# A change to a kernel

A Trainium2 kernel in raw Bass. Each change is traced through the code before it is run; then its result is given, and at the end why.

## The inputs

From the reference program:

~~~python
D_MODEL = 1024
BATCH = 1
SEQ = 256
DEPTH = 2
CHUNK = 64
Q_BLOCK = 128
HEAD_DIM = 64
N_HEADS_FOX = 6
N_HEADS_SB = 5
N_HEADS_DSA = 5
W_FOX = N_HEADS_FOX * HEAD_DIM
W_SB = N_HEADS_SB * HEAD_DIM
W_DSA = N_HEADS_DSA * HEAD_DIM
KV_LATENT = 128
N_IDX_HEADS = 4
IDX_DIM = 64
TOPK_MAX = 256
ROPE_THETA = 500000.0
ROPE_DIM = HEAD_DIM // 4
D_FF = 2816
N_BRANCH = 3
EPS = 1e-6
D_IN = 3 * W_FOX + N_HEADS_FOX + 3 * W_SB + W_DSA + KV_LATENT + N_IDX_HEADS * IDX_DIM + IDX_DIM + N_IDX_HEADS + N_BRANCH * D_MODEL
SWA_Q_HEADS = 8
SWA_KV_HEADS = 2
SWA_WINDOW = 128
MOBA_HEADS = 8
MOBA_BLOCK = 256
MOBA_TOPK = 3
MOBA_Q_CHUNK = 32
D_FF_2 = 4 * D_MODEL
ROPE_THETA_2 = 10000.0
NORM_EPS = 1e-6
NEG_INF = -1e30
SWA_Q_W = SWA_Q_HEADS * HEAD_DIM
SWA_KV_W = SWA_KV_HEADS * HEAD_DIM
MOBA_W = MOBA_HEADS * HEAD_DIM
IN_SPLITS = [SWA_Q_W, SWA_KV_W, SWA_KV_W, MOBA_W, MOBA_W, MOBA_W, D_MODEL, D_MODEL]
IN_W = int(sum(IN_SPLITS))
_drawn_inputs = setup_inputs
def setup_inputs(seed=0):
    out = dict(first_inputs(seed))
    for name, value in second_inputs(seed + 1).items():
        if name != "x":
            out[name + "_2"] = value
    return out
def setup_inputs(seed=0):
    import zlib
    import numpy as np
    out = dict(_drawn_inputs(seed))
    spreads = {}
    factors = {'g_kv_latent': 7.096,
     'g_idx_k': 3.031,
     'g_ffn2': 4.048,
     'g_final': 2.805,
     'rms_mix_2': 8.0,
     'q_norm_swa_2': 8.0,
     'k_norm_swa_2': 8.0,
     'q_norm_moba_2': 8.0,
     'k_norm_moba_2': 8.0,
     'swa_sinks_2': 8.0}
    for name, (base, spread) in spreads.items():
        noise = np.random.default_rng([zlib.crc32(name.encode()), seed]).standard_normal(out[name].shape)
        drawn = base * np.exp(spread * noise) if base else spread * noise
        out[name] = __import__('jax').numpy.asarray(drawn.astype(out[name].dtype))
    for name, factor in factors.items():
        out[name] = (out[name] * factor).astype(out[name].dtype)
    return out
~~~

## The kernel

This version passes the check below. Parts that the changes do not touch are left out, as marked.

~~~python
from contextlib import ExitStack
import numpy as np
import concourse.bass as bass
from concourse import mybir
ALU = mybir.AluOpType
ACT = mybir.ActivationFunctionType
AX = mybir.AxisListType
F32 = mybir.dt.float32
F32R = mybir.dt.float32r
I32 = mybir.dt.int32
P = 128
SEQ, D, LAYERS = 256, 1024, 2
NT = SEQ // P
KD = D // P
HD = 64
EPS = 1e-6
SCALE = HD ** -0.5
# ... lines 18 to 23 left out
FOX, SB, DSA, IDX = 6, 5, 5, 4
# ... lines 25 to 56 left out
ADA, MOD = 384, 6 * KD
ADA_CHUNKS = 6 * D // ADA // 2
ADA_ROWS = 6 * D // 2 // SEQ
# ... lines 60 to 64 left out
class LayerSems:
    def __init__(self, sem, parity):
        def one(name):
            return sem(f"{name}_{parity}")
# ... lines 69 to 72 left out
        self.low_copied = one("low_products_copied")
        self.up_added = one("up_sums_added")
        self.act_ready = one("act_ready")
        self.gated_ready = one("gated_ready")
        self.x_ready = one("x_ready")
        self.guess_ready = one("guess_ready")
# ... lines 79 to 84 stand in the diff
        self.proj_copied = one("proj_copied")
        self.scores_ready = one("scores_ready")
        self.scores_taken = one("scores_taken")
        self.max_ready = one("max_ready")
        self.probs_ready = one("probs_ready")
        self.abs_ready = one("abs_ready")
# ... lines 91 to 116 left out
        self.mod_ready = one("mod_ready")
# ... lines 118 to 138 left out
class Count:
# ... lines 140 to 149 left out
    def also(self, ins):
        ins.then_inc(self.sem, 1)
        self.n += 1
def feed_forward_steps(eng, tiles, step, chain=None):
# ... lines 154 to 156 left out
    before = chain.n if chain else 0
# ... lines 158 to 165 left out
        chain.loop = None
        chain.n = before + per * turns
# ... lines 168 to 198 left out
def build(nc, a):
    with ExitStack() as ctx:
# ... lines 201 to 217 left out
        small = put("small", [P, 64])
        ms = put("mean_squares", [P, 64])
        rs0 = put("rsqrt_guess", [P, 64])
        rt = put("rsqrt_temp", [P, 64])
        rstd = put("rstd", [P, 64])
# ... lines 223 to 226 left out
        half_ms = put("half_mean_squares", [P, NT])
        mod_raw = put("modulation_sums", [P, LAYERS * MOD])
        mod = put("modulation_columns", [P, MOD])
        ncol = put("norm_columns", [P, 2 * KD])
# ... lines 231 to 236 left out
        xn = put("x_normed", [P, NT, D], F32, mid)
# ... lines 238 to 284 left out
        gtb = put("residual_gain", [P, D], F32, end2)
        gfin = put("final_gain", [P, D], F32, max(end1, end2 + 4096))
# ... lines 287 to 307 left out
        final_gain_in, out_done = sem("final_gain_in"), sem("out_done")
# ... lines 309 to 311 left out
        layer_at = [0]
        def enter_layer(k):
            layer_at[0] = k
        def now():
            return sets[layer_at[0] % 2]
# ... lines 317 to 333 left out
        def _(sp):
            sp.dma_start(csilu[:, :], a["c"]).then_inc(small_in, 16)
            sp.dma_start(small[:, 0:NT].bitcast(I32), a["positions"]).then_inc(small_in, 16)
# ... lines 337 to 340 left out
            def late_constants():
                sp.dma_start(consts[:, P:C_ROPE], a["consts"][:, P:C_ROPE]).then_inc(consts_in, 16)
                sp.dma_start(gfin[:, :], a["g_final"]).then_inc(final_gain_in, 16)
# ... lines 344 to 376 left out
            for t in range(NT):
                for h in range(2):
                    sp.wait_ge(now().x_ready, 9 + 2 * t + h)
# ... lines 380 to 383 left out
        def _(pool):
# ... lines 385 to 421 left out
            for k in range(2 * LAYERS):
# ... lines 423 to 430 left out
                if blk == 1:
                    pool.wait_ge(now().scale_ready, 2 * (2 * NT) + 1)
                    ada_loads(l, 1)
                    turn_modulation(2 * l)
        def await_next_layer(eng, n0):
            if n0 and 0 < layer_at[0] < 2 * LAYERS - 1:
                eng.wait_ge(layer_open, layer_at[0])
# ... lines 438 to 453 left out
        TURNED = {1: lambda i: (tt1[:, i, :], SCALE if i >= 4 else 1.0),
# ... lines 455 to 461 left out
        def _(pe):
# ... lines 463 to 492 left out
            def norm(ada=None, before=0, behind=0):
                n = state["norms"] = state.get("norms", 0) + 1
                if ada:
                    ada[0]()
                hold(1, before)
                for t in range(NT):
                    pe.wait_ge(now().scale_ready, 2 * (NT * (n - 1) + t) + 1)
                    for k in (0, 4, 1, 5, 2, 6, 3, 7):
                        if k == 2:
                            pe.wait_ge(now().scale_ready, 2 * (NT * (n - 1) + t) + 2)
                        c = (k // 4) * SEQ + t * P
                        m = pe.transpose(ps[:, NORM_BANK + k % 4, c:c + P], xn[:, t, k * P:(k + 1) * P], ident)
                        if t == NT - 1 and k >= 4:
                            m.then_inc(now().turned, 1)
                hold(1, behind)
                state["h_waited"] = 0
                state["ada_copied"] = ada[1] if ada else None
# ... lines 510 to 585 left out
            def project_turned(l, blk, walk, count, copied_before):
                for g in range(count):
                    bank = (g + copied_before) % ROW_BANKS
                    pe.wait_ge(now().proj_copied, g + copied_before + 1 - ROW_BANKS)
                    for k in range(KD):
                        n, kind, _, _ = walk.tiles[g * KD + k]
                        need_h(k)
                        cols = (2, 1)[kind]
# ... lines 594 to 825 left out
            for blk in (1, 2):
                for l in range(LAYERS):
                    enter_layer(LAYERS * (blk - 1) + l)
                    state.clear()
                    if blk == 1:
                        norm(ada, behind=0 if l else 14)
                        feed_forward(l, 1, 0, FF1, 2)
                        norm(ada_rows(l, 0))
# ... lines 834 to 836 left out
                        pe.wait_ge(params_in[layer_at[0] % 2], 16 * (layer_at[0] // 2 + 1))
# ... lines 838 to 840 left out
                        norm(before=4)
                        feed_forward(l, 1, FF1 + 22, FF1, 2)
                        ada = ada_rows(l, FF1 + 22)
                    else:
                        norm(ada, before=10 if l else 20, behind=2)
# ... lines 846 to 853 left out
                        norm(before=8, behind=1)
                        feed_forward(l, 2, 18, FF2, 1, {1: lambda: spread_gain(2, 3), 2: lambda: spread_gain(3, 4)})
        @block.scalar
        def _(act):
# ... lines 858 to 860 left out
            def seen(s, name, k=1):
                state[name] = state.get(name, 0) + k
                act.wait_ge(s, state[name])
            def split_high(l, blk, kind, n, p=None, j=None, n0=None):
# ... lines 865 to 877 left out
                if j is None and n < 2 and layer_at[0]:
                    last = SL[1 if layer_at[0] <= LAYERS else 2]
# ... lines 880 to 885 left out
            def row_guesses(first=False):
                def square(t, h):
                    if not first:
                        seen(now().x_ready, "x")
                    c = slice(h * 512, (h + 1) * 512)
                    return act.activation(xn[:, t, c], x[:, t, c], ACT.Square, accum_out=ms[:, 2 * t + h:2 * t + h + 1])
                for t in range(NT):
                    if first:
                        act.wait_ge(x_in[t], 16)
                    chain(square(t, 0))
                    chain.also(act.activation(half_ms[:, t:t + 1], ms[:, 2 * t:2 * t + 1], ACT.Identity,
                                              scale=1.0 / D, bias=eps))
                    square(t, 1).then_inc(now().squares_ready, 1)
                    seen(now().squares_ready, "squares")
                    act.wait_ge(now().act_chain, chain.value())
# ... lines 901 to 910 stand in the diff
                    src = ps[:, NORM_BANK + k % 4, (k // 4) * SEQ:(k // 4 + 1) * SEQ]
                    if k < 4:
                        seen(now().turned, "turned")
                    if shifts is None:
                        if k >= 4:
                            act.wait_ge(now().hlo_ready, before + k - 3)
                        act.activation(hhi[:, k, :], src, ACT.Identity, scale=cols(k)).then_inc(now().hhi_ready, 1)
                    else:
                        if k >= 4 and k % 2 == 0:
                            act.wait_ge(now().hlo_ready, before + k - 2)
                        act.activation(modulated[:, (k // 2) % 2, k % 2, :], src, ACT.Identity, scale=cols(k),
                                       bias=shifts(k)).then_inc(now().hhi_ready, 1)
                if after:
                    after()
            def next_layer_high(n):
                k = layer_at[0]
                if k + 1 < 2 * LAYERS:
                    enter_layer(k + 1)
                    split_high((k + 1) % LAYERS, (k + 1) // LAYERS + 1, 0, n)
                    enter_layer(k)
# ... lines 931 to 937 stand in the diff
                    act.wait_ge(now().used[0], j + (n0 + 1))
                    if i is None and j == tiles - 2:
                        await_next_layer(act, n0)
                    closing = i is None and j == tiles - 1
                    if not closing:
                        act.activation(up_low[:, p, 0:gates, :], ps[:, gates * p:gates * (p + 1), SEQ:2 * SEQ],
                                       ACT.Copy).then_inc(now().low_copied, 1)
                    elif gates == 2:
                        act.activation(ex[:, p, :], ps[:, 2 * p, 0:SEQ], ACT.Tanh, scale=0.5).then_inc(now().act_ready, 1)
                    else:
                        act.activation(ex[:, p, :], ps[:, p, 0:SEQ], ACT.Relu).then_inc(now().act_ready, 1)
                    if gates == 2 and not closing:
                        act.wait_ge(now().up_added, j + (e0 + 1))
                        act.activation(ex[:, p, :], up_sum[:, p, 0, :], ACT.Tanh, scale=0.5).then_inc(now().act_ready, 1)
# ... lines 952 to 966 left out
                if layer_at[0] == 0 and n0 == 0:
# ... lines 968 to 974 left out
            def copy_projection(mark, out, src, scale):
                sem_, val = mark
                act.wait_ge({"a": now().used[0], "b": now().used[1], "g": now().group_done}[sem_], val)
                act.activation(out, src, ACT.Copy, scale=scale).then_inc(now().proj_copied, 1)
            def project_turned(l, blk, n0, groups_before):
                w = Walk(SL[blk], n0, 2, KD, groups_before)
                for g in range(QK_EARLY):
                    s, m = g // 3, g % 3
                    if m == 0:
                        split_high(l, blk, 1, n0 + s + 1)
                        if s == 1:
                            token_rsqrt(4)
# ... lines 987 to 1017 left out
            def item_softmax(blk, items, tick):
# ... lines 1019 to 1021 left out
                if kind in ("fox", "dsa", "swa", "moba"):
                    e = count_upto(items, tick, lambda k: k in ("fox", "dsa", "swa", "moba"))
                    act.wait_ge(now().max_ready, e)
                    if kind == "swa":
                        chain.also(act.activation(sinkexp[:, tick, :], rowmax[:, tick, :], ACT.Exp,
                                                  bias=pr()[:, P2_SINK + h:P2_SINK + h + 1]))
                    chain.also(act.activation(s[:, 0:P], s[:, 0:P], ACT.Exp, bias=rowmax[:, tick, 0:1],
                                              accum_out=rowsum[:, tick, 0:1]))
                    act.activation(s[:, P:3 * P], s[:, P:3 * P], ACT.Exp, bias=rowmax[:, tick, 1:2],
                                   accum_out=rowsum[:, tick, 1:2]).then_inc(now().probs_ready, 1)
            def stick_exp(items, tick):
                if 0 <= tick < len(items) and items[tick] and items[tick][0] == "sb":
                    act.wait_ge(now().stick_ready, count_upto(items, tick, lambda k: k == "sb"))
                    s = sm[:, tick % SLOTS, :]
                    act.activation(s, s, ACT.Exp).then_inc(now().probs_ready, 1)
            def item_early(blk, items, tick):
                kind, h = items[tick]
                bank = SCORE_BANKS[tick % 2]
                if kind == "sb":
# ... lines 1041 to 1043 left out
                    act.activation(aux[:, tick % 2, :], aux[:, tick % 2, :], ACT.Ln, bias=1.0).then_inc(now().log_ready, 1)
                elif kind in ("ckv", "kv", "turn", "idx"):
                    e = count_upto(items, tick, lambda k: k in ("ckv", "kv", "turn", "idx"))
                    act.wait_ge(now().prep_ready, e)
                    if kind == "ckv":
                        chain.also(act.activation(frow[:, :], ps[:, bank, SEQ:2 * SEQ], ACT.Copy))
                        act.activation(kvt[:, :], ps[:, bank, 0:SEQ], ACT.Identity,
                                       scale=pr()[:, P1_GKV:P1_GKV + 1]).then_inc(now().prep_copied, 1)
# ... lines 1052 to 1058 left out
                    else:
                        todo = TURNS[blk][h]
                        for q, (i, _, w) in enumerate(todo):
                            dst, scale = TURNED[blk](i)
                            m = act.activation(dst[0:w, :], ps[0:w, bank, (i % 2) * SEQ:(i % 2 + 1) * SEQ], ACT.Copy,
                                               scale=scale)
# ... lines 1065 to 1074 left out
            def gate_tile(blk, walk, g):
# ... lines 1076 to 1078 left out
                if g < late:
                    out, scale = qk1[:, g // 3, g % 3, :], SCALE if g < 3 else 1.0
                else:
                    out, scale = (g1 if blk == 1 else g2)[:, g - late, :], 1.0
                act.activation(out, ps[:, g % 2, 0:SEQ], ACT.Copy, scale=scale).then_inc(now().gate_copied, 1)
            def gate_tanh(blk, f):
# ... lines 1085 to 1087 left out
                act.activation(g, g, ACT.Tanh, scale=0.5).then_inc(now().gates_ready, 1)
# ... lines 1089 to 1104 left out
            def token_exp_log():
                act.wait_ge(now().tok_ask, 1)
                chain(act.activation(fsp[:, 1, :, :], fsp[:, 1, :, :], ACT.Exp, scale=-1.0))
                act.activation(fsp[:, 1, :, :], fsp[:, 1, :, :], ACT.Ln, bias=1.0).then_inc(now().tok_answer, 1)
            def token_rsqrt(width):
                seen(now().ms_ready, "ms")
                rsqrt(width, 1.0)
            TOKEN_WORK_ACT = {1: {},
                              2: {0: lambda: token_rsqrt(32)}}
            def turn_y(blk, tiles):
                for i in range(0, tiles, 2):
                    w = min(2, tiles - i)
                    seen(now().y_turned, "y_turned")
                    act.activation(yhi[:, i:i + w, :].rearrange("p a b -> p (a b)"), ps[:, (i // 2) % 4, 0:w * SEQ],
                                   ACT.Copy, scale=0.5).then_inc(now().yhi_ready, 1)
# ... lines 1120 to 1152 left out
            def gain_row(bank, h):
                seen(now().spread, "spread")
                act.activation(gtb[:, h * 512:(h + 1) * 512], ps[:, bank, :], ACT.Copy).then_inc(now().gain_copied, 1)
# ... lines 1156 to 1158 left out
            act.activation(small[:, 16:24], csilu[:, :], ACT.Exp, scale=-1.0).then_inc(setup_chain, 1)
            for blk in (1, 2):
                for l in range(LAYERS):
                    enter_layer(LAYERS * (blk - 1) + l)
                    state.clear()
                    chain.sem, chain.n = now().act_chain, 0
                    first = blk == 1 and l == 0
                    starts = dict(between=(lambda: split_high(l, blk, 0, 0)) if first else None,
                                  after=lambda: (split_high(l, blk, 0, 1) if first else None, split_high(l, blk, 1, 0)))
                    if blk == 1:
                        act.wait_ge(params_in[layer_at[0] % 2], 16 * (layer_at[0] // 2 + 1))
                        norm(lambda k: pr()[:, P1_G + k:P1_G + k + 1], first=l == 0, **starts)
                        feed_forward(l, 1, 0, FF1, 2)
                        norm(lambda k: pr()[:, P1_G + 8 + k:P1_G + 9 + k])
                        project_rows(l, 1, FF1, 2, 0)
                        done_groups = project_turned(l, 1, FF1 + 4, 4)
                        w = Walk(SLOTS1, FILL1, FILL_SLOTS1, KD, done_groups)
                        ticks(l, 1, schedule1(), QK_LATE + 24, w, FILL1)
                        turn_y(1, YT1)
                        up_and_out(l, 1, FF1 + 16)
                        norm(lambda k: pr()[:, P1_G + 16 + k:P1_G + 17 + k], after=lambda: split_high(l, 1, 0, FF1 + 23))
# ... lines 1180 to 1189 stand in the diff
                        gain_row(7, 1)
                        w = Walk(SLOTS2, 6, 6, KD, 6)
                        ticks(l, 2, schedule2(), 16, w, 6)
                        turn_y(2, YT2)
                        up_and_out(l, 2, 12)
                        norm(lambda k: ncol[:, KD + k:KD + k + 1], lambda k: mod[:, 24 + k:25 + k],
                             after=lambda: split_high(l, 2, 0, 19))
                        feed_forward(l, 2, 18, FF2, 1, {1: lambda: gain_row(2, 0), 2: lambda: gain_row(3, 1)})
        @block.vector
        def _(dve):
# ... lines 1200 to 1202 left out
            def seen(s, name, k=1):
                state[name] = state.get(name, 0) + k
                dve.wait_ge(s, state[name])
            def split_low(l, blk, kind, n, p=None, j=None, n0=None):
                slots = SL[blk]
                if j is None:
                    if n >= len(slots) or not slots[n][kind]:
                        return
                    p, width, count = n % 2, slots[n][kind] * P, parts_before(slots, kind, n + 1)
                else:
                    width, count = slots[n0][kind] * P, j + (parts_before(slots, kind, n0) + 1)
                dve.wait_ge(now().hi_ready[kind], count)
                dve.tensor_tensor(wlo[kind][:, p, 0:width], raw[kind][:, p, 0:width],
                                  whi[kind][:, p, 0:width].bitcast(F32), ALU.subtract).then_inc(lo_ready[kind], 1)
            def newton(width, scale):
                seen(now().guess_ready, "guess")
                w = slice(0, width)
                chain(dve.tensor_scalar(ms[:, w], ms[:, w], scale, EPS, ALU.mult, ALU.add))
                chain(dve.tensor_tensor(rt[:, w], rs0[:, w], ms[:, w], ALU.mult))
                chain(dve.scalar_tensor_tensor(rt[:, w], rt[:, w], -0.5, rs0[:, w], ALU.mult, ALU.mult))
                chain(dve.scalar_tensor_tensor(rstd[:, w], rt[:, w], 1.5, rs0[:, w], ALU.add, ALU.mult))
            def row_factor(t):
                c = slice(t, t + 1)
                total = ms[:, 8 + t:9 + t]
                seen(now().squares_ready, "squares")
                chain(dve.scalar_tensor_tensor(total, ms[:, 2 * t + 1:2 * t + 2], 1.0 / D, half_ms[:, c],
                                               ALU.mult, ALU.add))
                chain(dve.tensor_scalar(total, total, -0.5, None, ALU.mult))
# ... lines 1231 to 1246 stand in the diff
                                          ALU.mult).then_inc(now().scale_ready, 2)
                        continue
                    halves = [v[:, t, :].rearrange("p (a b) -> p a b", a=2) for v in (xn, x)]
                    for c in (slice(0, D // 4), slice(D // 4, D // 2)):
                        dve.tensor_scalar(halves[0][:, :, c], halves[1][:, :, c], rstd[:, t:t + 1], None,
                                          ALU.mult).then_inc(now().scale_ready, 1)
                if between:
                    between()
                if cols:
                    for k in range(KD):
                        seen(now().hhi_ready, "hhi")
                        src = ps[:, NORM_BANK + k % 4, (k // 4) * SEQ:(k // 4 + 1) * SEQ]
                        dve.scalar_tensor_tensor(hlo[:, k, :], src, cols(k), hhi[:, k, :].bitcast(F32), ALU.mult,
                                                 ALU.subtract).then_inc(now().hlo_ready, 1)
                else:
                    for k, end in ((0, 1), (1, 2), (2, 4), (4, 6), (6, 8)):
                        seen(now().hhi_ready, "hhi", end - k)
                        both = modulated[:, (k // 2) % 2, k % 2:k % 2 + end - k, :]
                        chain(dve.tensor_copy(hhi[:, k:end, :], both))
                        dve.tensor_tensor(hlo[:, k:end, :], both, hhi[:, k:end, :].bitcast(F32),
                                          ALU.subtract).then_inc(now().hlo_ready, end - k)
                if after:
                    after()
            def next_layer(work, *args):
                k = layer_at[0]
                if k + 1 < 2 * LAYERS:
                    enter_layer(k + 1)
                    work((k + 1) % LAYERS, (k + 1) // LAYERS + 1, *args)
                    enter_layer(k)
            def feed_forward(l, blk, n0, tiles, gates, extra={}):
# ... lines 1277 to 1280 left out
                def step(j, p, turn):
                    gated = fa if gates == 2 or p == 0 else fq
                    closing = turn is None and j == tiles - 1
                    if gates == 2:
# ... lines 1285 to 1291 left out
                        def ada_part(k):
# ... lines 1293 to 1298 left out
                            else:
                                m = dve.scalar_tensor_tensor(acc, w, cs, acc, ALU.mult, ALU.add)
                            if k < 3:
                                chain.also(m)
# ... lines 1303 to 1310 left out
                        else:
                            gate, up = up_sum[:, p, 0, :], up_sum[:, p, 1, :]
                            dve.wait_ge(now().low_copied, j + (s0 + 1))
                            dve.tensor_tensor(up_sum[:, p, :, :], ps[:, 2 * p:2 * p + 2, 0:SEQ], up_low[:, p, :, :],
                                              ALU.add).then_inc(now().up_added, 1)
# ... lines 1316 to 1319 left out
                        chain.also(dve.scalar_tensor_tensor(fq[:, :], ex[:, p, :], 1.0, gate, ALU.add, ALU.mult))
                        dve.wait_ge(now().dve_chain, chain.value())
                        chain.also(dve.tensor_tensor(fa[:, :], up, fq[:, :], ALU.mult))
# ... lines 1323 to 1327 left out
                        chain.also(dve.tensor_copy(ghi[:, p, :], gated[:, :]))
# ... lines 1329 to 1344 left out
                    else:
                        dve.wait_ge(now().low_copied, j + (s0 + 1))
                        chain(dve.tensor_tensor(up_sum[:, p, 0, :], ps[:, p, 0:SEQ], up_low[:, p, 0, :], ALU.add))
# ... lines 1348 to 1352 left out
                    if turn is None and n0 + j < FF1 - 1 or turn is None and n0:
                        split_low(l, blk, 0, n0 + j + 2)
                        split_low(l, blk, 1, n0 + j + 1)
                    elif turn is None:
                        pass
                    else:
                        split_low(l, blk, 0, None, p, j + 2, n0)
                        split_low(l, blk, 1, None, 1 - p, j + 1, n0)
                    if turn is None and j in extra:
                        extra[j]()
                    if n0 and turn is None and j == tiles - 3:
# ... lines 1364 to 1369 stand in the diff
                state["ffn"] = e0 + tiles
                closing = n0 > 0 and layer_at[0] < 2 * LAYERS - 1
                out_ready = last_layer_sems().x_ready if closing else now().x_ready
                for t in range(NT):
                    for h in range(2):
                        sum_complete(t, h, now().used[1], parts_before(SL[blk], 1, n0 + tiles))
                        c = slice(h * 512, (h + 1) * 512)
                        if blk == 1:
                            dve.scalar_tensor_tensor(x[:, t, c], ps[:, 4 + 2 * t + h, :], 0.25, x[:, t, c],
                                                     ALU.mult, ALU.add).then_inc(out_ready, 1)
                        else:
                            if t == 0 and h == 0:
                                seen(now().gain_copied, "gain", 2)
# ... lines 1383 to 1388 left out
            def sum_complete(t, h, last_sem, last_value):
                if (t, h) == (NT - 1, 1):
                    dve.wait_ge(last_sem, last_value)
                else:
                    seen(now().sums_ready, "sums")
            def gained_residual(t, h, out_ready):
                c = slice(h * 512, (h + 1) * 512)
                chain(dve.tensor_tensor(xn[:, t, c], ps[:, 4 + 2 * t + h, :], gtb[:, c], ALU.mult))
                dve.tensor_tensor(x[:, t, c], x[:, t, c], xn[:, t, c], ALU.add).then_inc(out_ready, 1)
            def gain_diagonals(g0, h):
                if h:
                    seen(now().spread, "spread", 2 if g0 != 16 else 1)
                cols = mod[:, g0 + 4 * h:g0 + 4 * h + 4]
                dve.tensor_tensor(diag[:, :, :], ident.unsqueeze(1).broadcast_to([P, 4, P]),
                                  cols.unsqueeze(2).broadcast_to([P, 4, P]), ALU.mult).then_inc(now().diag_ready, 1)
            def row_splits(l, blk, n0, pair):
                n = n0 + 2 * pair
                split_low(l, blk, 1, n + 1)
                split_low(l, blk, 0, n + 2)
                split_low(l, blk, 0, n + 3)
                split_low(l, blk, 1, n + 2)
            def projections1(l):
                chain.also(dve.memset(y1[:, :, 384 + SB * HD:768], 0.0))
                chain.also(dve.memset(y1[:, :, 768 + DSA * HD:YT1 * P], 0.0))
                row_splits(l, 1, FF1, 0)
                row_splits(l, 1, FF1, 1)
                split_low(l, 1, 1, FF1 + 5)
                tokens1()
                split_low(l, 1, 0, FF1 + 6)
                split_low(l, 1, 1, FF1 + 6)
                tokens1_forget()
                tokens1_index()
                split_low(l, 1, 0, FF1 + 7)
# ... lines 1422 to 1430 left out
            def item_early(blk, items, tick):
# ... lines 1432 to 1434 left out
                if kind in HEADS:
# ... lines 1436 to 1442 left out
                    if kind == "sb":
                        dve.tensor_tensor(s, ps[:, bank, 0:384], m, ALU.add).then_inc(now().scores_taken, 1)
# ... lines 1445 to 1449 left out
                    dve.tensor_tensor_reduce(s[:, P:3 * P], ps[:, bank, P:3 * P], m[:, P:3 * P], 1.0, PICKED,
                                             ALU.add, ALU.max, rowmax[:, tick, 1:2]).then_inc(now().scores_taken, 1)
# ... lines 1452 to 1536 left out
            def tokens1():
# ... lines 1538 to 1545 left out
                dve.tensor_scalar(ms[:, 2:4], ms[:, 2:4], 1.0 / HD, None, ALU.mult).then_inc(now().ms_ready, 1)
                bias = pr()[:, P1_BF:P1_BF + FOX].unsqueeze(1).broadcast_to([P, NT, FOX])
# ... lines 1548 to 1588 left out
            def tokens2_squares(c0, heads, copied):
# ... lines 1590 to 1595 left out
                dve.tensor_scalar(ms[:, 0:NT * heads], ms[:, 0:NT * heads], 1.0 / HD, None,
                                  ALU.mult).then_inc(now().ms_ready, 1)
# ... lines 1598 to 1640 left out
            def turn_y(first, tiles):
                for i in range(first, tiles, 2):
                    w = min(2, tiles - i)
                    seen(now().yhi_ready, "yhi")
# ... lines 1645 to 1648 left out
            def merge(l, blk, walk, n0, branches, gt):
                g = g1 if blk == 1 else g2
                split_low(l, blk, 0, n0 + 1)
                splits = [(k, n0 + i + d) for i in range(6) for k, d in ((1, 1), (0, 2))][:-2]
                def split_until(slot):
                    while splits and splits[0][1] <= slot + 1:
                        split_low(l, blk, *splits.pop(0))
# ... lines 1656 to 1659 left out
                for f in range(KD):
# ... lines 1661 to 1670 left out
                    dve.scalar_tensor_tensor(
# ... lines 1672 to 1674 left out
                        ALU.add, ALU.mult).then_inc(now().up_taken, 1)
# ... lines 1676 to 1678 left out
                    if branches == 3:
                        chain(dve.tensor_tensor(mt[:, 0, :], mt[:, 0, :], mt[:, 1, :], ALU.add))
                    dve.tensor_tensor(msum[:, f % 2, :], mt[:, 0, :], mt[:, branches - 1, :],
                                      ALU.add).then_inc(now().merged_sum, 1)
                    if f == KD - 1:
                        merged_low(f)
                    if splits[0][1] <= last_slot + 1:
                        split_low(l, blk, *splits.pop(0))
                while splits:
                    split_low(l, blk, *splits.pop(0))
                if gt:
                    seen(now().gain_copied, "gain", 2)
                for t in range(NT):
                    for h in range(2):
                        sum_complete(t, h, now().used[0], parts_before(SL[blk], 0, n0 + 6))
                        c = slice(h * 512, (h + 1) * 512)
                        if gt:
                            gained_residual(t, h, now().x_ready)
                        else:
                            dve.tensor_tensor(x[:, t, c], ps[:, 4 + 2 * t + h, :], x[:, t, c],
                                              ALU.add).then_inc(now().x_ready, 1)
            def modulation_columns(l, blk):
                dve.wait_ge(params_in[layer_at[0] % 2], 16 * (layer_at[0] // 2 + 1))
                dve.wait_ge(mod_in, 32 * (l + 1))
                chain(dve.tensor_tensor(mod[:, :], mod_raw[:, bass.ds(l * MOD, MOD)],
                                        pr()[:, P2_BADA:P2_BADA + MOD], ALU.add))
                chain(dve.tensor_scalar(small[:, 32:40], pr()[:, P2_SINK:P2_SINK + SWA], -1.0, None, ALU.mult))
                chain(dve.scalar_tensor_tensor(ncol[:, 0:KD], mod[:, 8:16], 1.0, pr()[:, P2_G:P2_G + 8],
                                               ALU.add, ALU.mult))
                dve.scalar_tensor_tensor(ncol[:, KD:2 * KD], mod[:, 32:40], 1.0, pr()[:, P2_G + 8:P2_G + 16],
                                         ALU.add, ALU.mult).then_inc(now().mod_ready, 1)
# ... lines 1710 to 1715 stand in the diff
            own(dve.tensor_copy(pick_row[:, :], flags))
            dve.wait_ge(small_in, 32)
            own(dve.tensor_copy(small[:, 4:4 + NT], small[:, 0:NT].bitcast(I32)))
            dve.memset(small[:, 61:62], 0.0).then_inc(setup_chain, 1)
            dve.wait_ge(setup_chain, 2)
            own(dve.tensor_scalar(small[:, 16:24], small[:, 16:24], 1.0, None, ALU.add))
            own(dve.reciprocal(small[:, 16:24], small[:, 16:24]))
            own(dve.tensor_tensor(csilu[:, :], csilu[:, :], small[:, 16:24], ALU.mult))
            dve.wait_ge(rope_in, 16)
            k_, tmp = angle_temp[:, 0, :, :, :], angle_temp[:, 1, :, :, :]
            for t in range(NT):
                own(dve.tensor_scalar(rope2[:, t, :, :],
                                      consts[:, C_INVF:C_INVF + ROPE2].unsqueeze(1).broadcast_to([P, 2, ROPE2]),
                                      small[:, 4 + t:5 + t], None, ALU.mult))
            for i, quarter in ((0, 0.25), (1, 0.0)):
                own(dve.tensor_scalar(k_[:, :, i, :], rope2[:, :, i, :], 1.0 / (2 * np.pi), quarter,
                                      ALU.mult, ALU.add))
            own(dve.tensor_scalar(k_, k_, 12582912.0, None, ALU.add))
            own(dve.tensor_scalar(k_, k_, 12582912.0, None, ALU.subtract))
            for part in TWO_PI:
                own(dve.tensor_scalar(tmp, k_, part, None, ALU.mult))
                own(dve.tensor_tensor(rope2[:, :, :, :], rope2[:, :, :, :], tmp, ALU.subtract))
            own(dve.tensor_scalar(rope2[:, :, 0, :], rope2[:, :, 0, :], 0.5 * np.pi, None, ALU.add))
            dve.tensor_scalar(rope2[:, :, :, :], rope2[:, :, :, :], 3.1415925, -3.1415925, ALU.min,
                              ALU.max).then_inc(angles_ready, 1)
            pending_ada = None
            for blk in (1, 2):
                for l in range(LAYERS):
                    enter_layer(LAYERS * (blk - 1) + l)
# ... lines 1745 to 1755 stand in the diff
                        norm(g, between=None if l else (lambda: split_low(l, blk, 0, 0)), after=first_splits)
                        feed_forward(l, 1, 0, FF1, 2)
                        norm(lambda k: g(8 + k), after=lambda: (keep_ada(l, 0, now()), split_low(l, 1, 1, FF1),
                                                                       split_low(l, 1, 0, FF1 + 1)))
                        dve.wait_ge(consts_in, 16)
                        projections1(l)
                        ticks(l, 1, schedule1(), QK_LATE + 24, FILL1)
                        turn_y(Y_EARLY, YT1)
                        merge(l, 1, Walk(SLOTS1, FF1 + 16, 3, YT1, G_AT[1]), FF1 + 16, 3, False)
                        norm(lambda k: g(16 + k), after=lambda: (split_low(l, 1, 0, FF1 + 23), split_low(l, 1, 1, FF1 + 22)))
                        feed_forward(l, 1, FF1 + 22, FF1, 2)
                        pending_ada = (l, 1, now())
# ... lines 1768 to 1776 stand in the diff
                        turn_y(Y_EARLY, YT2)
                        merge(l, 2, Walk(SLOTS2, 12, 3, YT2, G_AT[2]), 12, 2, True)
                        norm(after=lambda: (split_low(l, 2, 0, 19), split_low(l, 2, 1, 18)))
                        feed_forward(l, 2, 18, FF2, 1, {0: lambda: gain_diagonals(40, 0),
                                                        1: lambda: gain_diagonals(40, 1)})
def lay_out(inputs):
    a = {}
    def tiles(w, cols):
        n_l, k, n = w.shape
        return w.reshape(n_l, k // P, P, n // cols, cols).transpose(0, 3, 2, 1, 4)
    def pad(w, rows=None, cols=None):
        out = np.zeros((w.shape[0], rows or w.shape[1], cols or w.shape[2]), w.dtype)
# ... lines 1789 to 1800 left out
    for name, gu, down in (("w1_ffn_a", "w_ffn1_gu", "w_ffn1_down"), ("w1_ffn_b", "w_ffn2_gu", "w_ffn2_down")):
        t = as_tiles(inputs[gu])
        both = np.concatenate([t[:, :FF1], t[:, FF1:]], axis=2)
        a[name + "_a"] = both.transpose(0, 1, 3, 2, 4).reshape(LAYERS, FF1, P, 16 * P)
        a[name + "_b"] = inputs[down].reshape(LAYERS, FF1, P, D)
    t = as_tiles(inputs["w_up_2"])
    a["w2_ffn_a"] = t.transpose(0, 1, 3, 2, 4).reshape(LAYERS, FF2, P, 8 * P)
    a["w2_ffn_b"] = inputs["w_down_2"].reshape(LAYERS, FF2, P, D)
    w, at, cut = inputs["w_in"], 0, {}
    for key, n in (("qa", 384), ("ka", 384), ("va", 384), ("fa", FOX), ("qb", 320), ("kb", 320), ("vb", 320),
                   ("qc", 320), ("ckv", 128), ("qi", 256), ("ki", 64), ("wi", IDX), ("gates", 3 * D)):
# ... lines 1812 to 1814 left out
    slots = [pad(np.concatenate([cut[k] for k in g], axis=2), cols=384) for g in groups]
# ... lines 1816 to 1825 left out
    parts("w1_late", as_tiles(np.concatenate(slots[4:6], axis=2)).reshape(LAYERS, 48, P, P), 2)
    for k in range(2):
        a["w1_proj_" + "ab"[k]] = np.concatenate([in_rows[k], in_turned[k], a.pop("w1_late_" + "ab"[k])], axis=1)
    g = as_tiles(cut["gates"]).reshape(LAYERS, 3, KD, KD, P, P).transpose(0, 2, 1, 3, 4, 5)
    parts("w1_gate", g.reshape(LAYERS, 192, P, P), 8)
    up = np.concatenate([pad(inputs["w_up_fox"], rows=384), pad(inputs["w_up_sb"], rows=384),
                         pad(inputs["w_up_dsa"], rows=384)], axis=1)
    parts("w1_up", as_tiles(up).reshape(LAYERS, 72, P, P), 3)
    def out_parts(name, w):
        parts(name, w.reshape(LAYERS, KD, P, KD, P).transpose(0, 1, 3, 2, 4).reshape(LAYERS, 64, P, P), 3)
# ... lines 1836 to 1839 left out
    g = as_tiles(w[:, :, W_IN2:]).reshape(LAYERS, 2, KD, KD, P, P).transpose(0, 2, 1, 3, 4, 5)
    parts("w2_gate", g.reshape(LAYERS, 128, P, P), 6)
    up = np.concatenate([inputs["w_o_swa_2"], inputs["w_o_moba_2"]], axis=1)
    parts("w2_up", as_tiles(up).reshape(LAYERS, 64, P, P), 3)
    a["w2_ada"] = tiles(inputs["w_ada_2"], ADA).reshape(LAYERS, 2 * ADA_CHUNKS, P, 2, KD // 2, ADA).transpose(
        0, 1, 3, 2, 4, 5)
    def cols(v):
# ... lines 1847 to 1897 left out
~~~

## The check

Each version is built for the chip and then run in the instruction-level simulator with its race detector on. The run must end, and the outputs must be finite and agree with the reference within bounds. A version can fail by a data race, a semaphore race, a deadlock, NaN or inf, wrong values, a read of memory that it has not written, or a refusal by the build. The simulator fills memory that was never written with NaN and refuses most reads of bytes that still belong to an earlier tile. The race detector takes semaphore waits and drains, with what follows from them, as order. Queue order serves between TensorE's matmuls and transposes, except in the row-tile case below; on another engine it does not order a compute instruction's write after an earlier compute instruction's read, whatever the distance. It also counts as data races, when nothing orders them, two engines on one PSUM bank and 32-partition quadrant, reads included; two matmuls from different row tiles of one tiling mode into one bank and quadrant; and two Pool instructions in which different Q7 cores both read or both write the same 16 partitions, the cores being counted from each operand's start partition. A wait on an engine's compute instruction covers its earlier compute instructions. Most reads of SBUF or PSUM bytes last written under another tensor's name are refused, padding included.

## Change 1, to the kernel above

~~~diff
--- before.py
+++ after.py
@@ -79,6 +79,7 @@
         self.scale_ready = one("scale_ready")
         self.ms_ready = one("ms_ready")
         self.squares_ready = one("squares_ready")
+        self.row_squares = one("row_squares")
         self.turned = one("turned")
         self.hhi_ready = one("hhi_ready")
         self.hlo_ready = one("hlo_ready")
@@ -901,10 +902,27 @@
                     chain(act.activation(rs0[:, t:t + 1], ms[:, 2 * t + 1:2 * t + 2], ACT.Ln, scale=1.0 / D,
                                          bias=half_ms[:, t:t + 1]))
                     act.activation(rs0[:, t:t + 1], rs0[:, t:t + 1], ACT.Exp, scale=-0.5).then_inc(now().guess_ready, 1)
-            def norm(cols, shifts=None, between=None, after=None, first=False):
+            def joint_guesses():
+                for t in range(NT):
+                    for h in range(2):
+                        seen(now().x_ready, "x")
+                        c = slice(h * 512, (h + 1) * 512)
+                        act.activation(xn[:, t, c], x[:, t, c], ACT.Square,
+                                       accum_out=ms[:, 2 * t + h:2 * t + h + 1]).then_inc(now().row_squares, 1)
+                    act.wait_ge(now().row_squares, 2 * t + 2)
+                    act.activation(half_ms[:, t:t + 1], ms[:, 2 * t:2 * t + 1], ACT.Identity, scale=EPS / D,
+                                   bias=eps_squared).then_inc(now().squares_ready, 1)
+                for t in range(NT):
+                    seen(now().ms_ready, "ms")
+                    chain(act.activation(rs0[:, t:t + 1], ms[:, 8 + t:9 + t], ACT.Ln))
+                    act.activation(rs0[:, t:t + 1], rs0[:, t:t + 1], ACT.Exp, scale=-0.5).then_inc(now().guess_ready, 1)
+            def norm(cols, shifts=None, between=None, after=None, first=False, joint=False):
                 before = KD * state.get("norms", 0)
                 state["norms"] = state.get("norms", 0) + 1
-                row_guesses(first)
+                if joint:
+                    joint_guesses()
+                else:
+                    row_guesses(first)
                 if between:
                     between()
                 for k in range(KD):
@@ -931,7 +949,7 @@
             def rsqrt(width, scale):
                 chain(act.activation(rs0[:, 0:width], ms[:, 0:width], ACT.Ln, scale=scale, bias=eps))
                 act.activation(rs0[:, 0:width], rs0[:, 0:width], ACT.Exp, scale=-0.5).then_inc(now().guess_ready, 1)
-            eps = small[:, 60:61]
+            eps, eps_squared = small[:, 60:61], small[:, 62:63]
             def feed_forward(l, blk, n0, tiles, gates, extra={}):
                 e0 = tiles - 1 if blk == 1 and n0 else 0
                 def step(j, p, i):
@@ -1180,10 +1198,10 @@
                         feed_forward(l, 1, FF1 + 22, FF1, 2)
                     else:
                         act.wait_ge(params_in[layer_at[0] % 2], 16 * (layer_at[0] // 2 + 1))
+                        norm(lambda k: ncol[:, k:k + 1], lambda k: mod[:, k:k + 1],
+                             between=lambda: act.wait_ge(now().mod_ready, 1), after=starts["after"], joint=l == 0)
                         if l == 0:
-                            row_guesses()
-                        norm(lambda k: ncol[:, k:k + 1], lambda k: mod[:, k:k + 1],
-                             between=lambda: act.wait_ge(now().mod_ready, 1), after=starts["after"])
+                            token_rsqrt(NT)
                         project_rows(l, 2, 0, 2, 0, {1: lambda: token_rsqrt(20)})
                         gain_row(6, 0)
                         project_rows(l, 2, 4, 1, 2)
@@ -1231,16 +1249,53 @@
                 seen(now().guess_ready, "guess")
                 chain(dve.scalar_tensor_tensor(rt[:, c], rs0[:, c], total, rs0[:, c], ALU.mult, ALU.mult))
                 chain(dve.scalar_tensor_tensor(rstd[:, c], rt[:, c], 1.5, rs0[:, c], ALU.add, ALU.mult))
+            def joint_factor(t):
+                total, part = ms[:, 8 + t:9 + t], ms[:, 10 + t:11 + t]
+                for h in range(2):
+                    c = slice(h * 512, (h + 1) * 512)
+                    s = ms[:, 4 + 2 * t + h:5 + 2 * t + h]
+                    if h:
+                        seen(now().squares_ready, "squares")
+                        chain(dve.scalar_tensor_tensor(part, ms[:, 4 + 2 * t:5 + 2 * t], 1.0 / D, half_ms[:, t:t + 1],
+                                                       ALU.mult, ALU.add))
+                    dve.wait_ge(now().row_squares, 2 * t + h + 1)
+                    chain(dve.tensor_tensor_reduce(xn[:, t, c], xn[:, t, c], gtb[:, c], 1.0, 0.0, ALU.mult, ALU.add, s))
+                chain(dve.scalar_tensor_tensor(part, ms[:, 2 * t + 1:2 * t + 2], EPS / D, part, ALU.mult, ALU.add))
+                dve.scalar_tensor_tensor(total, s, 1.0 / D, part, ALU.mult, ALU.add).then_inc(now().ms_ready, 1)
+            def joint_scale(t):
+                c = slice(t, t + 1)
+                total = ms[:, 8 + t:9 + t]
+                dve.wait_ge(now().ms_ready, t + 1)
+                seen(now().guess_ready, "guess")
+                chain(dve.tensor_scalar(total, total, -0.5, None, ALU.mult))
+                chain(dve.scalar_tensor_tensor(rt[:, c], rs0[:, c], total, rs0[:, c], ALU.mult, ALU.mult))
+                chain(dve.scalar_tensor_tensor(rstd[:, c], rt[:, c], 1.5, rs0[:, c], ALU.add, ALU.mult))
+            def joint_norm():
+                for t in range(NT):
+                    joint_factor(t)
+                for t in range(NT):
+                    joint_scale(t)
+                    if t < NT - 1:
+                        dve.scalar_tensor_tensor(xn[:, t, :], x[:, t, :], rstd[:, t:t + 1], gfin[:, :], ALU.mult,
+                                                 ALU.mult).then_inc(now().scale_ready, 2)
+                        continue
+                    halves = [v.rearrange("p (a b) -> p a b", a=2) for v in (xn[:, t, :], x[:, t, :], gfin[:, :])]
+                    for c in (slice(0, D // 4), slice(D // 4, D // 2)):
+                        dve.scalar_tensor_tensor(halves[0][:, :, c], halves[1][:, :, c], rstd[:, t:t + 1],
+                                                 halves[2][:, :, c], ALU.mult, ALU.mult).then_inc(now().scale_ready, 1)
+            def final_mean_squares():
+                chain(dve.tensor_reduce(rt[:, 0:NT], ms[:, 0:2 * NT].rearrange("p (t h) -> p t h", h=2), AX.X, ALU.add))
+                dve.tensor_scalar(ms[:, 0:NT], rt[:, 0:NT], 1.0 / D, None, ALU.mult).then_inc(now().ms_ready, 1)
+                dve.wait_ge(now().ms_ready, NT + 1)
             def final_norm():
-                dve.wait_ge(final_gain_in, 16)
+                newton(NT, 1.0)
                 for t in range(NT):
-                    row_factor(t)
-                    for h in range(2):
-                        c = slice(h * 512, (h + 1) * 512)
-                        dve.scalar_tensor_tensor(x[:, t, c], x[:, t, c], rstd[:, t:t + 1], gfin[:, c],
-                                                 ALU.mult, ALU.mult).then_inc(now().x_ready, 1)
-            def norm(cols=None, between=None, after=None):
-                for t in range(NT):
+                    chain.also(dve.scalar_tensor_tensor(x[:, t, :], x[:, t, :], rstd[:, t:t + 1], gfin[:, :],
+                                                        ALU.mult, ALU.mult))
+            def norm(cols=None, between=None, after=None, joint=False):
+                if joint:
+                    joint_norm()
+                for t in (() if joint else range(NT)):
                     row_factor(t)
                     if t < NT - 1:
                         dve.tensor_scalar(xn[:, t, :], x[:, t, :], rstd[:, t:t + 1], None,
@@ -1364,6 +1419,9 @@
                         await_next_layer(dve, n0)
                         if layer_at[0] >= LAYERS - 1:
                             next_layer(modulation_columns)
+                        if layer_at[0] == LAYERS - 1:
+                            dve.wait_ge(final_gain_in, 16)
+                            chain.also(dve.tensor_tensor(gtb[:, :], gfin[:, :], gfin[:, :], ALU.mult))
                     if n0 and turn is None and j == (tiles - 2 if gates == 2 else tiles - 1):
                         next_layer(split_low, 0, 0)
                 feed_forward_steps(dve, tiles, step, chain)
@@ -1710,6 +1768,7 @@
                 dve.wait_ge(now().mod_ready, 1)
             own = Count(dve, setup_vector)
             own(dve.memset(small[:, 60:61], EPS))
+            own(dve.memset(small[:, 62:63], EPS * EPS))
             flags = rowsum[:, :, :].rearrange("p a b -> p (a b)")[:, 0:2 * ADA_ROWS - 1]
             own(dve.memset(flags, 0.0))
             own(dve.memset(flags[:, ADA_ROWS - 1:ADA_ROWS], 1.0))
@@ -1745,11 +1804,14 @@
                     state.clear()
                     chain.sem, chain.n = now().dve_chain, 0
                     def first_splits(ada=pending_ada):
-                        if blk == 1 or l:
-                            split_low(l, blk, 0, 1)
+                        if blk == 2 and l == 0:
+                            final_mean_squares()
+                        split_low(l, blk, 0, 1)
                         if ada:
                             keep_ada(*ada)
                         split_low(l, blk, 1, 0)
+                        if blk == 2 and l == 0:
+                            final_norm()
                     pending_ada = None
                     if blk == 1:
                         g = lambda k: pr()[:, P1_G + k:P1_G + k + 1]
@@ -1768,9 +1830,7 @@
                     else:
                         if l == 0:
                             dve.wait_ge(tables_ready, 1)
-                            final_norm()
-                            split_low(l, blk, 0, 1)
-                        norm(after=first_splits)
+                        norm(after=first_splits, joint=l == 0)
                         gain_diagonals(16, 0)
                         projections2(l)
                         ticks(l, 2, schedule2(), 16, 6)
~~~

### Trace

1. Hunks in order.
 - Semaphore set: `row_squares` is added per parity.
 - ACT: `joint_guesses` is added. It uses xn, ms[0:4], half_ms, ms[8:10] and rs0, with x_ready, row_squares, squares_ready, ms_ready and guess_ready. `norm` gains `joint`.
 - ACT: `eps_squared` is small[:, 62:63].
 - ACT block 2, l == 0: the separate `row_guesses()` goes. `joint=l == 0` and a later `token_rsqrt(NT)` come in.
 - DVE: `joint_factor`, `joint_scale`, `joint_norm` and `final_mean_squares` are added and `final_norm` is rewritten (ms[0:12], half_ms, rs0, rt, rstd, xn, gtb, gfin, x).
 - DVE feed-forward tail: in layer 1, gtb = gfin².
 - DVE setup: memset of small[:, 62:63].
 - DVE `first_splits`: `split_low(l, blk, 0, 1)` now always runs here, and the final norm is placed around the splits.
 - DVE block 2: the old `final_norm()` and its early split go.

2. Arithmetic. Let S1 be the sum of x² and S2 the sum of x²g². Two norms in sequence give the factor (S2/D + EPS·(S1/D + EPS))^-0.5. `half_ms` holds ms[2t]·EPS/D + EPS². `part` adds ms[4+2t]/D, then ms[2t+1]·EPS/D, and `total` adds s/D. All terms are present once, so the formula holds. The scaling then multiplies x by rstd and gfin, which is what the two norms produce.

3. Does the removal of four `x_ready` increments starve a waiter? Layer 2 receives four from layer 1's closing feed-forward and four from its merge. ACT takes 1 to 4 in `joint_guesses` and 5 to 8 in the second norm. The output wait `9 + 2 * t + h` matches layer 3, which gets 4 + 4 + 4. The counts meet.

4. `row_squares`, `ms_ready` and `guess_ready` in layer 2. ACT raises row_squares to 4, and DVE waits for 1, 2, 3, 4. DVE raises ms_ready to 1 and 2, and ACT's `seen` waits for 1 and 2. `final_mean_squares` makes it 3, which `token_rsqrt(NT)` takes as its third. guess_ready reaches 1, 2, 3, and DVE takes 1 and 2 in `joint_scale` and 3 in `newton`. The counts agree, and no wait points forward into work queued behind it.

5. ms columns: squares in 0 to 3, weighted sums in 4 to 7, totals in 8 and 9, parts in 10 and 11. They are disjoint. Each sum is written under `chain(...)` before its read. `final_mean_squares` overwrites ms[0:2] only after squares_ready 2, which follows ACT's reads, and after its own chained reduce.

6. Can `final_norm` write x while an earlier `joint_scale` still reads it on DVE? Queue order does not settle this. `joint_scale` raises scale_ready to 2, 3, 4. PE waits for 4 before the k = 2 transpose of t = 1, its later `turned` increments reach ACT, and DVE takes all eight hhi_ready before `after()`. That chain of waits orders the write after the reads. The merge's later read of x follows chain waits that count `chain.also`.

7. gtb. DVE writes it in layer 1 at j == tiles - 3, after `dve.wait_ge(final_gain_in, 16)`. The later wait on `chain.value()` in that feed-forward covers the write. ACT's `gain_row(6, 0)` overwrites gtb after ms_ready 3, which follows all four weighted reduces.

8. small column 62 is memset in setup, under that name, far ahead of ACT's read in layer 2. `tensor_tensor_reduce` uses the argument order of its existing call, and its operands are float SBUF tensors over all partitions.

9. The moved `split_low(l, blk, 0, 1)` takes the position it already has when l is 1, after the norm. DVE's hi_ready counts are unchanged because the order within kind 0 stays slot 0, then slot 1.

10. `squares_ready` on ACT. In `joint_guesses` the Identity activation does `.then_inc(now().squares_ready, 1)` for t = 0 and 1, so layer 2's semaphore reaches 2. The function waits on `row_squares` and never calls `seen(now().squares_ready, "squares")`, so ACT's `state["squares"]` remains unset. DVE does call `seen` in `joint_factor`, so its own count is 2.

11. Does that matter later? Layer 2's second norm, after `up_and_out(l, 2, 12)`, has joint False and runs `row_guesses`. `state.clear()` runs only at a layer's start, and both norms belong to layer 2 and the same semaphore. At t = 0:
 - `chain(square(t, 0))` and `chain.also(...)` for half_ms.
 - `square(t, 1).then_inc(now().squares_ready, 1)` raises the semaphore from 2 to 3 on completion.
 - `seen(now().squares_ready, "squares")` asks for 1, already met.
 - `act.wait_ge(now().act_chain, chain.value())` covers the instructions up to half_ms, issued before `square(t, 1)`.
 - Ln then reads `ms[:, 2 * t + 1:2 * t + 2]`, the accumulator output of `square(t, 1)`.

 At t = 1 the wait asks for 2 while its own square brings 4. It is met early as well.

12. Is there another order between that square and the Ln? No wait stands between the act_chain wait and `chain(act.activation(rs0...Ln`. Both are on ACT. The Trainium skill's VectorE page reports a ScalarE accumulator output read stale by the next op that used it as its scale operand, with no semaphore between. Here it is the main input, but the lack of ordering is the same. In the base kernel `row_guesses` ran twice and kept the state in step, so the wait really covered the square. The change breaks that pairing.

13. DVE's `row_factor` in that norm asks for 3 and 4, which is correct, so the fault lies on ACT alone. The increments of squares_ready are all from ACT, with the first two long complete, so this is not an ambiguous semaphore but a missing order on data.

14. Forecast: in the second norm of block 2, layer 0, Ln reads ms[:, 1] (then ms[:, 3]) unordered with the Square that accumulates it, on every schedule. Any numeric effect would be secondary, because Newton's step starts from the guess. No deadlock or build refusal shows in the printed lines, so a data race on ms is expected first.

Verdict before the run: it fails with a data race (chance of passing: 5 in 100).

### Result

The version failed with a data race.

~~~text
RaceCondition: Single-core race (core 0)
READ(mean_squares_61) without proper synchronization with prior op WRITE(mean_squares_61) which is Activation instruction #1002, but this READ is only synchronized with Activation instructions through #1001.
Prior Instruction I-12153 : ACT Activation wait:S[x_ready_0]>=6 out=[dt.float32@x_normed_77_set+512:[[2048, 128], [1, 512]], dt.float32@mean_squares_61_set+1:[[64, 128], [1, 1]]] in=[dt.float32@residual_55_set+512:[[2048, 128], [1, 512]], 0, 1, 0] func=ActivationFunctionType.Square  update:S[squares_ready_0]++1
Current Instruction I-12156 : ACT Activation wait:S[act_chain_0]>=38 out=[dt.float32@rsqrt_guess_62_set:[[64, 128], [1, 1]]] in=[dt.float32@mean_squares_61_set+1:[[64, 128], [1, 1]], dt.float32@half_mean_squares_69_set:[[2, 128], [1, 1]], 0.0009765625, 0] func=ActivationFunctionType.Ln  update:S[act_chain_0]++1
~~~

## Trying a fix

Steps 10 to 12 found it: Square I-12153 (#1002, waiting `x_ready_0>=6`) writes `mean_squares_61` column 1. Ln I-12156 waits for `act_chain_0>=38`, synchronized only through #1001. The joint path must count its two `squares_ready` increments in ACT's state.

~~~diff
--- before.py
+++ after.py
@@ -913,4 +913,5 @@
                     act.activation(half_ms[:, t:t + 1], ms[:, 2 * t:2 * t + 1], ACT.Identity, scale=EPS / D,
                                    bias=eps_squared).then_inc(now().squares_ready, 1)
+                    seen(now().squares_ready, "squares")
                 for t in range(NT):
                     seen(now().ms_ready, "ms")
~~~

ACT waits for 1 and 2 in the joint norm and for 3 and 4 in the second norm, so each later Ln waits for its own Square. Each increment waited for is already queued on ACT, so no deadlock arises, and DVE's counts stay the same. The remaining risk is a fault in the final layers that the early stop hid, or the values of the fused norms. Chance of passing: 88 in 100.

The patched version passed the check.

The run confirms that counting the two joint increments closes the race, and the check found no other fault behind it; the patched version was not run on a chip. The patch cures the fault. It also adds two waits: ACT now waits for each Identity of `joint_guesses` before its next activation. Advancing `state["squares"]` by two without waiting would give the second norm the same targets (not run). The forecast's remaining risks did not appear.

## Why change 1 failed

The rule is the check's: a wait orders the instructions that it counts, and ACT queue order does not order a read after a write. In the passing kernel each `row_guesses` call made the `squares_ready` increment and the matching `seen` together, so the wait before each Ln could be met only by its own Square.

On a chip harm is likely (not run): one Newton step after the guess would not undo a stale sum.

The trace in hindsight. The forecast was right, and steps 10 to 12 decided it. The message confirms the t = 0 pair; the t = 1 pair follows from the same count.

Step 6, "`joint_scale` raises scale_ready to 2, 3, 4": the loop of `joint_norm` reads x and raises scale_ready, while `joint_scale` only computes rstd; the order that the step derives still holds. Step 12, "In the base kernel `row_guesses` ran twice": it ran three times in that layer, the bare call and one in each norm. Step 14, "Any numeric effect would be secondary": `row_factor` takes a single Newton step from rs0, so a badly wrong guess gives a wrong rstd.

The patched version passes with the joint code otherwise unchanged, so the doubts of steps 3 to 9 end harmlessly under the check, including gtb's placement, which step 7 left to omitted lines.

To carry over. When a function that both increments a semaphore and advances a running wait count on it is replaced, check that, on every engine that keeps such a count and waits by it later, the count still advances by as much as the semaphore is incremented. If it falls behind, a later wait in the same layer can be met early.
